# A change to a kernel

A Trainium2 kernel in raw Bass. Each change is traced through the code before it is run; then its result is given, and at the end why.

## The inputs

From the reference program:

~~~python
D_MODEL = 1024
BATCH = 1
SEQ = 256
DEPTH = 2
CHUNK = 64
CONV_CH = 512
CONV_WIDTH = 3
GLA_HEADS = 4
GLA_DK = 64
GLA_DV = 128
GLA_KW = GLA_HEADS * GLA_DK
GLA_VW = GLA_HEADS * GLA_DV
GATE_RANK = 16
GATE_NORMALIZER = 16.0
GATE_LOG_MIN = -1.0
MIX_WIDTH = CONV_CH + GLA_VW
IN_WIDTH = 3 * CONV_CH + 2 * GLA_KW + 2 * GLA_VW + GATE_RANK
IN_SPLITS = (
    CONV_CH,
    2 * CONV_CH,
    3 * CONV_CH,
    3 * CONV_CH + GLA_KW,
    3 * CONV_CH + 2 * GLA_KW,
    3 * CONV_CH + 2 * GLA_KW + GLA_VW,
    3 * CONV_CH + 2 * GLA_KW + 2 * GLA_VW,
)
D_FF = 2816
N_EXPERTS = 8
TOP_K = 2
D_FF_EXPERT = 2816
N_DENSE = (DEPTH + 1) // 2
N_MOE = DEPTH // 2
DEEPNORM_ALPHA = (2.0 * DEPTH) ** 0.25
DEEPNORM_BETA = (8.0 * DEPTH) ** -0.25
LN_EPS = 1e-5
RMS_EPS = 1e-6
N_A = DEPTH // 2
N_B = DEPTH - N_A
PLE_DIM = 256
FOX_HEADS = 16
FOX_HEAD_DIM = D_MODEL // FOX_HEADS
FOX_IN = 3 * D_MODEL + FOX_HEADS
FOX_GATE_BIAS = 3.0
MLA_HEADS = 16
QK_NOPE_DIM = 128
BLOCK_Q = 128
def setup_inputs(seed=0):
    out = dict(first_inputs(seed))
    for name, value in second_inputs(seed + 1).items():
        if name != "x":
            out[name + "_2"] = value
    return out
def setup_inputs(seed=0):
    import zlib
    import numpy as np
    out = dict(_drawn_inputs(seed))
    spreads = {}
    factors = {'gk_b': 8.0,
     'gla_norm_w': 5.828,
     'ple_b_gate_2': 8.0,
     'fox_b_f_2': 44.576,
     'mla_q_norm_2': 8.0,
     'kv_norm_2': 8.0}
    for name, (base, spread) in spreads.items():
        noise = np.random.default_rng([zlib.crc32(name.encode()), seed]).standard_normal(out[name].shape)
        drawn = base * np.exp(spread * noise) if base else spread * noise
        out[name] = __import__('jax').numpy.asarray(drawn.astype(out[name].dtype))
    for name, factor in factors.items():
        out[name] = (out[name] * factor).astype(out[name].dtype)
    return out
~~~

## The kernel

This version passes the check below. Parts that the changes do not touch are left out, as marked.

~~~python
from contextlib import ExitStack
from functools import partial
import numpy as np
import concourse.bass as bass
from concourse import mybir
F32 = mybir.dt.float32
F32R = mybir.dt.float32r
U32 = mybir.dt.uint32
ALU = mybir.AluOpType
ACT = mybir.ActivationFunctionType
AX = mybir.AxisListType
P = 128
S = 256
T = S // P
# ... lines 15 to 17 left out
CONV = 512
WIDTH = 3
EVEN = 112
HEADS = 4
DK = 64
DV = 128
CHUNK = 64
KW = HEADS * DK
VW = HEADS * DV
RANK = 16
C_B, C_C, C_H = 0, CONV, 2 * CONV
C_Q = 3 * CONV
C_K = C_Q + KW
C_V = C_K + KW
C_G = C_V + VW
C_LOW = C_G + VW
FF = 2816
FU = 256
NU = FF // FU
EXPERTS = 8
ALPHA = (2.0 * DEPTH) ** 0.25
LN_EPS = 1e-5
RMS_EPS = 1e-6
FOX_H = 16
FOX_D = 64
MLA_H = 16
NOPE = 128
ROPE = 64
VH = 128
QLORA = 384
KVLORA = 256
THETA = 10000.0
MASKED = -1e30
RW = 2
RD = 2
WSLOT = 4096
DSLOT = 2048
NEED_WIDE = 16
UNITS = 6
WCOLS = 512
RING = 6
WIDE_RING = 8
DOWN_RING = 4
def expert_pieces():
    order = []
    for e in range(2):
        for u in range(UNITS):
            order += [("both", e, u, q) for q in range(4)] if u == UNITS - 1 else \
                [(kind, e, u, q) for kind in ("gate", "up") for q in range(4)]
            behind = (e, u - 1) if u else ((0, UNITS - 1) if e else None)
            if behind:
                order += [("down", *behind, q) for q in range(unit_chunks(behind[1]))]
    return order + [("down", 1, UNITS - 1, q) for q in range(unit_chunks(UNITS - 1))]
def unit_chunks(u):
    return 2 if u == UNITS - 1 else 4
PIECES = expert_pieces()
PAIR = len(PIECES)
PIECE_AT = {piece: at for at, piece in enumerate(PIECES)}
UP_PIECES = [at for at, piece in enumerate(PIECES) if piece[0] != "down"]
DOWN_PIECES = [at for at, piece in enumerate(PIECES) if piece[0] == "down"]
PAIRS = 4
def unit_before(e, u):
    return (e, u - 1) if u else ((0, UNITS - 1) if e else None)
ADA_COLS = 2048
ADA_ROWS = 24
GLA_CHUNKS = (3, 4, 1, 2, 5, 0)
GROUP_0_WIDE = (2, 3, 4, 5)
GROUP_0_DOWN = (0, 1, 6, 7)
# ... lines 86 to 94 stand in the diff
GROUPS = len(HEAD_GROUPS)
PROBS = 4
CONST_COLS = {}
_col = 0
for _name, _w in (("ident", P), ("cum", P),
                  ("suffix", P), ("tri", P), ("ones", P), ("open", P), ("causal", P), ("slots", P), ("chunks", 2), ("experts", EXPERTS),
                  ("cos", T * ROPE // 2), ("sin", T * ROPE // 2), ("minushalf", T * HEADS), ("filled", 8)):
    CONST_COLS[_name] = (_col, _col + _w)
    _col += _w
NCONST = _col
def constants():
    c = np.zeros((P, NCONST), np.float32)
    j, i = np.meshgrid(np.arange(P), np.arange(P), indexing="ij")
    same = j // CHUNK == i // CHUNK
    def put(name, value):
        a, b = CONST_COLS[name]
        c[:, a:b] = value
    put("ident", j == i)
    put("cum", same & (j <= i))
    put("suffix", same & (j > i))
    put("tri", j <= i)
    put("ones", 1.0)
    put("causal", np.where(i <= j, 0.0, MASKED))
    put("chunks", np.arange(P)[:, None] // CHUNK == np.arange(2)[None, :])
    put("slots", np.arange(P)[None, :])
    put("experts", np.arange(EXPERTS)[None, :])
    half = ROPE // 2
    inv = np.float32(THETA) ** (-np.arange(half, dtype=np.float32) * np.float32(2.0 / ROPE))
    ang = np.arange(S, dtype=np.float32)[:, None] * inv[None, :].astype(np.float32)
    put("cos", np.cos(ang).reshape(T, P, half).transpose(1, 0, 2).reshape(P, T * half))
    put("sin", np.sin(ang).reshape(T, P, half).transpose(1, 0, 2).reshape(P, T * half))
    put("minushalf", -0.5)
    return c
class Tally:
    DELTA = {
        "start": dict(),
        "ada": dict(w=2),
        "adasum": dict(),
        "mod": dict(src=2),
        "turned": dict(),
        "modT": dict(),
        "tr8": dict(tg=4),
        "gla": dict(g=12, w=6, dve=2, pool=2, lo=24, lin=18),
        "out1": dict(w=2, acc=2, lo=8, lin=4),
        "out2": dict(w=4, acc=2, lo=16, lin=12),
        "ln": dict(dve=2, pool=2, free=1, src=2, ln=1),
        "trs8": dict(tg=4, act=4),
        "ffn": dict(g=2 * NU, tg=NU + 1, w=NU, d=NU, act=3 * NU + 1, lo=6 * NU),
        "moe": dict(lo=PAIR * PAIRS),
        "router": dict(g=4, act=1, dve=3),
        "kvdown": dict(w=1, dve=3, pool=2),
        "kvturn": dict(tg=2),
        "fox": dict(g=12 + GROUPS, tg=GROUPS, w=6, act=1 + GROUPS, dve=2, acc=4, free=4, lo=24, lin=18),
        "mla": dict(g=24 + 24 + GROUPS, tg=2 + 4 + GROUPS, w=7, act=2 + GROUPS, dve=3, pool=2, acc=8, free=8),
        "ple": dict(g=4, w=2, act=2, acc=2, lo=8),
    }
    def __init__(self):
        self.g = self.tg = self.w = self.d = self.act = self.dve = 0
        self.pool = self.acc = self.free = self.src = self.ln = self.lo = self.lin = 0
    def after(self, kind):
        new = Tally()
        e = self.DELTA[kind]
        new.g, new.tg = self.g + e.get("g", 0), self.tg + e.get("tg", 0)
# ... lines 158 to 181 left out
def build(nc, I, out):
# ... lines 183 to 208 left out
    with ExitStack() as ctx:
# ... lines 210 to 235 left out
        BIG = 2 * 4096
        ARENA = BIG + 15360 + 768
        arena = sb("arena", ARENA)
# ... lines 239 to 241 left out
        uh = split_tensor("u_hi", KD * S, arena_at)
# ... lines 243 to 311 left out
        z1 = hbuf[:, :].rearrange("p (t c) -> p t c", t=T)
# ... lines 313 to 321 left out
        proj = area(BIG + 6144, T, 3088)
        convw = area(BIG + 12320, WIDTH, CONV)
# ... lines 324 to 401 left out
        g_read = sem("g_read")
# ... lines 403 to 455 left out
        gla_normed = sem("gla_heads_normed")
        gla_silu = sem("gla_silu_ready")
        gla_y = sem("gla_half_ready")
        conv_cleared = sem("conv_first_rows_cleared")
        conv_shifted = sem("conv_rows_shifted")
# ... lines 461 to 485 left out
        hi_ready = sem("hi_ready")
# ... lines 487 to 587 left out
        def flat(ap):
            return {2: lambda a: a, 3: lambda a: a.rearrange("p a b -> p (a b)")}[len(ap.shape)](ap)
        def swiglu(arg):
            if arg == "dense":
                return I["ffn_w_gate"][0], I["ffn_w_up"][0], I["ffn_w_down"][0]
            name, i = arg
            w = I[f"{name}_w_in_2"][i]
            return w[:, 0:FF], w[:, FF:2 * FF], I[f"{name}_w_out_2"][i]
        block = ctx.enter_context(nc.Block())
        @block.sync
        def _(sp):
            released = []
            state_w = {"w": 0}
            def wait_slot(half=1):
                w = state_w["w"]
                if w >= RW:
                    s, v = released[w - RW]
                    if s is lo_ready and half == 0:
                        v -= 2
                    sp.wait_ge(s, v)
            def fill(view_k, kt, cols, freed_by):
                w = state_w["w"]
                dst = wide[w % RW][:, 0:kt * cols].rearrange("p (k c) -> p k c", k=kt)
                cut = (kt + 1) // 2
                wait_slot(0)
                sp.dma_start(dst[:, 0:cut], view_k[:, 0:cut]).then_inc(wide_full[w % RW], 16)
                wait_slot()
                sp.dma_start(dst[:, cut:kt], view_k[:, cut:kt]).then_inc(wide_full2[w % RW], 16)
                released.append(freed_by)
                state_w["w"] = w + 1
            def kview(w_ap):
                return w_ap.rearrange("(k p) c -> p k c", p=P)
            def ada_row(l, group, k):
                return kview(I["ada_w"][l])[:, k, group * ADA_COLS:(group + 1) * ADA_COLS]
            def fill_mini(l, i, group, k, used):
                if used:
                    sp.wait_ge(ada_used, ADA_ROWS * l + used)
                sp.dma_start(down[i % RD][:, :], ada_row(l, group, k)).then_inc(mini_full[i % RD], 16)
            def fill_ada(l):
                for i in range(2):
                    fill_mini(l, i, 0, GROUP_0_DOWN[i], 0)
                for h, k in enumerate(GROUP_0_WIDE):
                    w = state_w["w"]
                    wait_slot(h % 2)
                    full = (wide_full, wide_full2)[h % 2]
                    sp.dma_start(wide[w % RW][:, h % 2 * ADA_COLS:(h % 2 + 1) * ADA_COLS], ada_row(l, 0, k)) \
                        .then_inc(full[w % RW], 16)
                    if h % 2:
                        released.append((ada_used, ADA_ROWS * l + k + 1))
                        state_w["w"] = w + 1
                if l == 0:
                    sp.dma_start(con[:, :], I["con"]).then_inc(s_con, 16)
                for i in range(2, 4):
                    fill_mini(l, i, 0, GROUP_0_DOWN[i], i - 1)
            def mixer_half(l, c, half, n):
                w = state_w["w"]
                v = kview(I["w_in"][l])[:, :, GLA_CHUNKS[c] * 512:(GLA_CHUNKS[c] + 1) * 512] if c < 6 else \
                    kview(I["w_out"][l])[:, :, (c - 6) * 512:(c - 5) * 512]
                wait_slot(half)
                rows = slice(4 * half, 4 * half + 4)
                from_rows = rows if c < 6 else slice(4 - 4 * half, 8 - 4 * half)
                sp.dma_start(wide[w % RW][:, :].rearrange("p (k c) -> p k c", k=KD)[:, rows], v[:, from_rows]) \
                    .then_inc((wide_full, wide_full2)[half][w % RW], 16)
# ... lines 651 to 656 stand in the diff
                sp.dma_start(gv[:, :, 1], kview(up)[:, :, bass.ds(at, FU)]).then_inc(wide_full2[slot], 16)
            def load_down(dslot, dn, at):
                sp.dma_start(down[dslot][:, :].rearrange("p (f c) -> p f c", f=2),
                             dn[bass.ds(at, FU), :].rearrange("(f p) c -> p f c", p=P)).then_inc(down_full[dslot], 16)
            for index, (kind, arg, n, _) in enumerate(steps):
                behind_moe = index == MOE_AT + 3
                if kind == "ada":
                    fill_ada(arg)
                elif kind == "gla":
# ... lines 666 to 671 stand in the diff
                            fill_mini(arg, at, 2, at, 2 * KD + at - 1 if at >= 2 else 0)
                        else:
                            fill_mini(arg, 4 + at, 1 + at // KD, at % KD, (7, 8)[at] if at < 2 else 7 + at)
                elif kind == "out1" and arg[0] == "w_out":
                    pass
                elif kind in ("out1", "out2"):
                    name, i = arg
                    w_ap = {"w_out": I["w_out"], "fox": I["fox_w_o_2"], "mla": I["mla_w_o_2"]}[name][i]
                    v, kt = kview(w_ap), (KD if kind == "out1" else 2 * KD)
                    cols = WSLOT // kt
                    for c in range(D // cols):
                        fill(v[:, :, c * cols:(c + 1) * cols], kt, cols, (lo_ready, n.lo + 4 * c + 4))
                elif kind == "ffn":
                    gate, up, dn = swiglu(arg)
                    def step_in(j, c):
                        if j >= RW:
                            sp.wait_ge(lo_ready, up_pieces(c - RW, 3) + n.lo)
                        elif j and behind_moe:
                            sp.wait_ge(wide_full2[n.w % RW], NEED_WIDE * (n.w // RW + 1))
                        load_up((n.w + j) % RW, gate, up, c * FU)
                        if j:
                            down_in(j - 1, c - 1)
                    def down_in(j, c):
                        if j >= RD:
                            sp.wait_ge(lo_ready, down_pieces(c - RD, 1, NU) + n.lo)
                        elif n.lo:
                            sp.wait_ge(lo_ready, n.lo)
                            if arg == "dense":
                                sp.wait_ge(ada_used, ADA_ROWS)
                        load_down((n.d + j) % RD, dn, c * FU)
                    for c in range(3):
                        if c < RW:
                            wait_slot()
                            state_w["w"] += 1
                            released.append((lo_ready, n.lo + up_pieces(c, 3)))
                        step_in(c, c)
                    with sp.Fori(0, (NU - 3) // 2) as i:
                        for j in (3, 4):
                            step_in(j, i * 2 + j)
                    down_in(NU - 1, NU - 1)
                    for c in range(RW, NU):
                        released.append((lo_ready, n.lo + up_pieces(c, 3)))
                    state_w["w"] += NU - RW
                elif kind == "moe":
                    gates, ups, dns = I["moe_w_gate"][0], I["moe_w_up"][0], I["moe_w_down"][0]
                    sp.wait_ge(ada_used, ADA_ROWS * DEPTH)
                    def load_piece(p, at):
                        what, e, u, q = PIECES[at]
                        dst, full, j, ring = raw_piece(n, at)
                        same = DOWN_PIECES if what == "down" else UP_PIECES
                        before = p * PAIR + (same[j - ring] if j >= ring else same[j - ring] - PAIR)
                        sp.wait_ge(lo_ready, n.lo + (before + 1 if before >= 0 else (0 if j >= 4 or what == "down" else -4)))
                        if what == "down":
                            row = u * WCOLS + q * P
                            sp.dma_start(dst, dns[2 * p + e, row:row + P, :]).then_inc(full, 16)
                        elif what == "both":
                            halves = dst.rearrange("p (k h f) -> p k h f", k=2, h=2)
                            for h, part in enumerate((gates, ups)):
                                sp.dma_start(halves[:, :, h], kview(part[2 * p + e])[:, 2 * q:2 * q + 2, u * WCOLS:FF]) \
                                    .then_inc(full, 16)
                        else:
                            part = (gates if what == "gate" else ups)[2 * p + e]
                            sp.dma_start(dst.rearrange("p (k f) -> p k f", k=2),
# ... lines 735 to 766 left out
            for t in range(T):
                sp.wait_ge(src_ready, tallies[-1].src - T + t + 1)
                sp.dma_start(out[0, t * P:(t + 1) * P, :], x[:, t, :]).then_inc(s_out, 16)
            sp.wait_ge(s_out, 16 * T)
        @block.tensor
        def _(pe):
# ... lines 773 to 802 left out
            def attention(n, g0, tg0, norm0, scores_of, vcols, first_piece):
                filled = [j for j, _, _ in bank_filled(vcols)]
                for i in range(GROUPS + 3):
# ... lines 806 to 816 left out
                    if i >= 3:
# ... lines 818 to 827 left out
                        order = [(k, b) for k in range(len(heads)) for b in range(t + 1)] if vcols == VH else \
                            [(k, b) for pair in pairs for b in range(t + 1) for k in (pair, pair + 1)]
                        for k, b in order:
# ... lines 831 to 1492 left out
            for index, (kind, arg, n, before) in enumerate(steps):
# ... lines 1494 to 1565 left out
                elif kind == "gla":
# ... lines 1567 to 1596 left out
                    def turn_q_k():
                        pe.wait_ge(gla_scaled, T * (arg + 1))
                        for bank in range(2):
                            for j in range(2 * T):
                                a, t = divmod(j, T)
                                block = kinv[:, t, tok(a)] if bank else proj[:, t, C_Q + a * P:C_Q + (a + 1) * P]
# ... lines 1603 to 1612 left out
                    def chunk_state(c):
# ... lines 1614 to 1619 left out
                        for a in range(2):
                            last = mm(A[:, c % 2, a * KW:(a + 1) * KW], proj[r, t, C_K + a * P:C_K + (a + 1) * P],
                                      proj[r, t, C_V + a * KW:C_V + (a + 1) * KW], True, True)
                        last.then_inc(gla_kv, 1)
                    def heads_out(t):
                        pe.wait_ge(gla_state, 2 * arg + t + 1)
                        bank = A[:, 1 - t, :]
                        for h in range(HEADS):
                            mm(bank[:, tok(h)], stm[:, h % 2, T * (h // 2) + t, :],
                               proj[:, t, C_V + h * DV:C_V + (h + 1) * DV], h == 0, False)
# ... lines 1630 to 1638 left out
                    def between(c, q):
# ... lines 1640 to 1668 left out
                        if p == 22:
                            pe.wait_ge(g_read, n.g + 10)
                            for t in range(T):
                                pe.wait_ge(gla_y, T * arg + t + 1)
# ... lines 1673 to 1806 left out
        def _(act):
# ... lines 1808 to 1814 left out
            def evac(tg, dst, cols=4 * P, rows=P, func=ACT.Copy, scale=1.0):
                act.wait_ge(t_done, tg + 1)
                nc.scalar.activation(flat(dst), TB[0:rows, tg % 2, 0:cols], func, scale=scale).then_inc(t_evac, 1)
            def log_gate(g, dst, cols):
                act.wait_ge(g_done, g + 1)
                link(nc.scalar.activation(dst, G[:, g % 2, 0:cols], ACT.Abs))
                link(nc.scalar.activation(dst, dst, ACT.Exp, scale=-1.0))
                nc.scalar.activation(dst, dst, ACT.Ln, bias=1.0).then_inc(act_ready, 1)
# ... lines 1823 to 2053 left out
            def read_bank(g, dst, cols):
                act.wait_ge(g_done, g + 1)
                nc.scalar.activation(flat(dst), G[:, g % 2, 0:cols], ACT.Copy).then_inc(g_read, 1)
# ... lines 2057 to 2100 left out
            for index, (kind, arg, n, before) in enumerate(steps):
# ... lines 2102 to 2113 left out
                elif kind == "trs8":
# ... lines 2115 to 2123 left out
                    if next_kind == "ple":
                        act.wait_ge(ple_turned, plan[index + 1][1] + 1)
                        nc.scalar.activation(flat(pT), G[:, 1, :], ACT.Copy).then_inc(ple_turned_read, 1)
                    groups = 2
                    dst = uh[:, :].rearrange("p (k s) -> p k s", k=4 * groups)
                    for i in range(T * groups):
                        t, j = turn_order(i, groups, before)
                        act.wait_ge(t_done, n.tg + i + 1)
                        to = halfhv if before == "gla" and i < T else dst[:, 4 * j:4 * j + 4]
                        nc.scalar.activation(to[:, :, t * P:(t + 1) * P],
                                             TB[:, (n.tg + i) % 2, :].rearrange("p (k s) -> p k s", k=4), ACT.Copy) \
                            .then_inc(act_ready, 1)
                        if before == "gla" and i == 1:
                            mixer_out_piece(m, 4)
                            mixer_out_piece(m, 5)
                        if plan[index + 1][0] == "kvdown" and i == 1:
                            act.wait_ge(g_done, n.g)
                            for q in range(4):
                                dense_rounder(m)(0, 0, q)
                            latent_squares(0)
                elif kind == "out1" and arg[0] == "w_out":
                    for p in (6, 7):
                        mixer_out_piece(n, p)
                elif kind in ("out1", "out2"):
                    chunks = 2 if kind == "out1" else 4
                    for p in range(2, 4 * chunks):
                        c, q = divmod(p, 4)
                        w = n.w + c
                        if q % 2 == 0:
                            act.wait_ge((wide_full2 if q else wide_full)[w % RW], NEED_WIDE * (w // RW + 1))
                        if chunks == 2:
                            if p >= 6:
                                act.wait_ge(lin_used, n.lin + p - 5)
                        elif c < chunks - 1:
                            act.wait_ge(lin_used, n.lin + p - 1)
                        elif q >= 2:
                            act.wait_ge(lin_used, n.lin + p - 3)
                        nc.scalar.activation(out_tiles(chunks, c, q)[0][:, :],
                                             wide[w % RW][:, q * 1024:(q + 1) * 1024], ACT.Copy).then_inc(hi_ready, 1)
                elif kind == "tr8":
                    if plan[index + 1][0] == "mla":
                        kv_read(n, 0)
                    for i in range(2 * T):
                        t, j = divmod(i, 2)
                        act.wait_ge(t_done, n.tg + i + 1)
                        nc.scalar.activation(uT[:, 4 * j:4 * j + 4, t * P:(t + 1) * P],
                                             TB[:, (n.tg + i) % 2, :].rearrange("p (k s) -> p k s", k=4), ACT.Copy) \
                            .then_inc(t_evac, 1)
                elif kind == "gla":
                    def log_terms():
                        act.wait_ge(gla_logit, arg + 1)
                        terms = lsg.rearrange("p t c -> p (t c)")
                        link(nc.scalar.activation(terms, A[:, 1, :], ACT.Abs))
                        link(nc.scalar.activation(terms, terms, ACT.Exp, scale=-1.0))
                        nc.scalar.activation(terms, terms, ACT.Ln, bias=1.0).then_inc(gla_log, 1)
                    def exponentials(t):
                        act.wait_ge(gla_cum, T * arg + t + 1)
                        bank = A[:, 1 - t, :]
                        nc.scalar.activation(e3[:, t, 0:2 * KW], bank, ACT.Exp)
                        nc.scalar.activation(e3[:, t, 2 * KW:3 * KW], bank[:, 0:KW], ACT.Exp, scale=-1.0).then_inc(gla_exp, 1)
                    def squares(t):
                        act.wait_ge(gla_out, T * arg + t + 1)
                        for h in range(HEADS):
# ... lines 2187 to 2199 stand in the diff
                        linear(n, (p,), g_done, lambda c: n.g + 2 * c + 2)
                        if p == 2:
                            log_terms()
                        if p == 4:
                            act.wait_ge(gla_dec, arg + 1)
                            nc.scalar.activation(small[:, 52:60], A[:, 0, 0:8], ACT.Exp).then_inc(gla_dec_ready, 1)
                            exponentials(0)
                        if p == 5:
                            exponentials(1)
                        if p == 9:
                            for bank, dst in enumerate((gqT, gkT)):
                                act.wait_ge(gla_turned, 2 * arg + bank + 1)
                                nc.scalar.activation(flat(dst), A[:, bank, :], ACT.Copy).then_inc(gla_turns, 1)
                        if p == 17:
# ... lines 2214 to 2221 stand in the diff
                                nc.scalar.activation(proj[:, t, C_G:C_G + VW], gla_bank(4, t), ACT.Silu).then_inc(gla_silu, 1)
                    if arg == 0:
                        act.wait_ge(s_rout, 16)
                        nc.scalar.activation(rout_hi[:, :], routw[:, :], ACT.Copy).then_inc(rout_hi_ready, 1)
                    out = steps[index + 2][2]
# ... lines 2227 to 2232 stand in the diff
                    run_dense(n, tail_piece(index), late_order(index))
                elif kind == "moe":
                    act.wait_ge(dve_ready, n.dve)
                    full = act.value_load(crowded[0:1, 0:1], min_val=0, max_val=1)
                    next_piece = dense_rounder(steps[index + 3][2])
                    with act.If(full == 0):
                        run_packed(n, next_piece)
                    with act.Else():
                        with act.Fori(0, PAIRS) as i:
                            run_all(n, i)
                        act.wait_ge(moe_used, PAIRS * PAIR + RING)
                        for q in range(4):
                            next_piece(0, 0, q)
                elif kind == "router":
                    act.wait_ge(src_ready, n.src)
                    for t in range(T):
                        nc.scalar.activation(l_hi[t][:, :], src[:, t, :], ACT.Copy).then_inc(moe_src_hi, 1)
                    act.wait_ge(dve_ready, n.dve + 1)
                    nc.scalar.activation(e2, gap, ACT.Exp).then_inc(act_ready, 1)
                elif kind == "kvdown":
                    latent_squares(1)
                    act.wait_ge(kv_squared, T)
                elif kind == "kvturn":
                    evac(n.tg, ckvT)
                    evac(n.tg + 1, krT, S)
                elif kind == "fox":
                    act.wait_ge(s_attn, 64)
                    nc.scalar.activation(fgate_hi[:, :], fgate_raw, ACT.Copy).then_inc(gate_hi_ready, 1)
                    for p in (4, 5):
                        act.wait_ge(lin_used, n.lin + p - 3)
                        linear(n, (p,), g_done, None, head=True)
                    linear(n, range(6, 10), g_done, lambda c: n.g + 2 * c + 2)
                    act.wait_ge(gate_logits, 1)
                    nc.scalar.activation(gate_T, A[0:FOX_H, 2, 0:S], ACT.Copy).then_inc(gate_logits_read, 1)
                    linear(n, range(10, 12), g_done, lambda c: n.g + 2 * c + 2)
                    for t in range(T):
                        act.wait_ge(gate_done, t + 1)
                        last = nc.scalar.activation(flt[:, t, :], A[:, t, 0:FOX_H], ACT.Abs)
                    link(last)
                    link(nc.scalar.activation(flt, flt, ACT.Exp, scale=-1.0))
                    linear(n, range(12, 14), g_done, lambda c: n.g + 2 * c + 2)
                    nc.scalar.activation(flt, flt, ACT.Ln, bias=1.0).then_inc(act_ready, 1)
                    linear(n, range(14, 18), g_done, lambda c: n.g + 2 * c + 2)
                    act.wait_ge(gate_summed, 1)
                    nc.scalar.activation(nc_parts[:, :], A[:, 2, 0:S], ACT.Copy, scale=-1.0).then_inc(gate_turned, 1)
                    linear(n, range(18, 24), g_done, lambda c: n.g + 2 * c + 2)
                    attention(n, steps[index + 1][2], n.tg, 0, True)
                elif kind == "mla":
                    for t in range(T):
                        act.wait_ge(dq_done, t + 1)
                        nc.scalar.activation(hbuf[:, t * QLORA:(t + 1) * QLORA], A[:, t, 0:QLORA], ACT.Square,
                                             accum_out=ssq[:, t, 0:1]).then_inc(act_ready, 1)
                    kv_read(n, 1)
                    evac(n.tg, cqT[:, 0:2, :])
                    evac(n.tg + 1, cqT[:, 2, :], S)
                    for c in range(4):
                        g = n.g + 24 + 6 * c + 2
                        act.wait_ge(g_read, g)
                        for h in range(4):
                            read_bank(g + h, qnT[:, 4 * c + h, :], S)
                    for j in range(4):
                        evac(n.tg + 2 + j, qrT[:, 2 * j:2 * j + 2, :])
                    attention(n, steps[index + 1][2], n.tg + 6, GROUPS, False)
# ... lines 2296 to 2417 left out
        def _(dve):
# ... lines 2419 to 2424 left out
            def copy_out(g, dst, cols, scale=None):
                dve.wait_ge(g_done, g + 1)
                if scale is None:
                    V.tensor_copy(flat(dst), G[:, g % 2, 0:cols]).then_inc(g_read, 1)
                else:
                    V.tensor_scalar(dst, G[:, g % 2, 0:cols], scale, None, ALU.mult).then_inc(g_read, 1)
# ... lines 2431 to 2439 left out
            def rope(dst, lo, hi, cos, sin, t1):
                half = ROPE // 2
                link(V.tensor_tensor(t1, hi, sin, ALU.mult))
                link(V.tensor_tensor(dst[0], lo, cos, ALU.mult))
                link(V.tensor_tensor(dst[0], dst[0], t1, ALU.subtract))
                link(V.tensor_tensor(t1, lo, sin, ALU.mult))
                link(V.tensor_tensor(dst[1], hi, cos, ALU.mult))
                return V.tensor_tensor(dst[1], dst[1], t1, ALU.add)
# ... lines 2448 to 2981 left out
            for index, (kind, arg, n, before) in enumerate(steps):
# ... lines 2983 to 2996 left out
                elif kind == "gla":
# ... lines 2998 to 3001 left out
                                                    op0=ALU.min, op1=ALU.subtract))
                        V.tensor_scalar(gk.rearrange("p t c -> p (t c)"), terms, 1.0 / 16.0, -1.0, ALU.mult, ALU.max) \
                            .then_inc(gla_gk, 1)
                    def scaled(t):
                        dve.wait_ge(g_read, n.g + t + 1)
                        dve.wait_ge(gla_exp, T * arg + t + 1)
                        q, k = proj[:, t, C_Q:C_Q + KW], proj[:, t, C_K:C_K + KW]
                        V.scalar_tensor_tensor(out=q, in0=q, scalar=DK ** -0.5, in1=e3[:, t, 0:KW],
                                               op0=ALU.mult, op1=ALU.mult)
                        link(V.tensor_tensor(kinv[:, t, :], k, e3[:, t, 2 * KW:3 * KW], ALU.mult))
                        V.tensor_tensor(k, k, e3[:, t, KW:2 * KW], ALU.mult).then_inc(gla_scaled, 1)
                    def masked(f):
                        dve.wait_ge(gla_scores, 2 * arg + f + 1)
                        V.tensor_tensor(stm[:, f], A[:, f, :].rearrange("p (h i) -> p h i", h=HEADS),
                                        C("cum").unsqueeze(1).to_broadcast([P, HEADS, P]), ALU.mult).then_inc(gla_masked, 1)
                    def states(c):
                        dve.wait_ge(gla_kv, 3 * arg + c + 1)
                        dve.wait_ge(gla_dec_ready, arg + 1)
                        for f in range(2):
                            r = slice(DK * f, DK * f + DK)
                            for a in range(2):
                                kv = A[r, c % 2, a * KW + f * DV:a * KW + (f + 1) * DV]
                                if c == 0:
                                    last = V.tensor_copy(state[r, 0, a, f * DV:(f + 1) * DV], kv)
                                else:
                                    last = V.scalar_tensor_tensor(out=state[r, c, a, f * DV:(f + 1) * DV],
                                                                  in0=state[r, c - 1, a, f * DV:(f + 1) * DV],
                                                                  scalar=dec[r, c // 2, a, c % 2:c % 2 + 1], in1=kv,
                                                                  op0=ALU.mult, op1=ALU.add)
                        return last
                    def mean_square(t):
                        dve.wait_ge(gla_squares, T * arg + t + 1)
                        V.tensor_scalar(ve[:, t, 0:HEADS], ssq[:, t, 0:HEADS], 1.0 / DV, RMS_EPS,
                                        ALU.mult, ALU.add).then_inc(dve_ready, 1)
                    def normed(t):
                        dve.wait_ge(pool_ready, n.pool + t + 1)
                        y = src[:, t, CONV:CONV + VW]
                        for h in range(HEADS):
                            last = V.scalar_tensor_tensor(out=y[:, h * DV:(h + 1) * DV], in0=A[:, 1 - t, h * DV:(h + 1) * DV],
                                                          scalar=rstd[:, t, h:h + 1], in1=gnw, op0=ALU.mult, op1=ALU.mult)
                        last.then_inc(gla_normed, 1)
                    def conv_rows():
                        link(V.memset(z1[0:1, 0, :], 0.0))
                        V.memset(proj[0:2, 0, C_H:C_H + CONV], 0.0).then_inc(conv_cleared, 1)
                    def conv_term(back):
                        z = (proj[:, :, C_C:C_C + CONV], z1, proj[:, :, C_H:C_H + CONV])[back]
                        to = (proj[:, :, C_B:C_B + CONV], z1, proj[:, :, C_H:C_H + CONV])[back]
                        if back == 0:
                            dve.wait_ge(g_read, n.g + 8)
                        else:
                            dve.wait_ge(conv_cleared, arg + 1)
                            dve.wait_ge(conv_shifted, 96 * (arg + 1))
                        V.tensor_tensor(to, z, convw[:, WIDTH - 1 - back, :].unsqueeze(1).to_broadcast([P, T, CONV]),
                                        ALU.mult).then_inc(conv_scaled, 1)
                    def conv_add(back):
                        dve.wait_ge(conv_scaled, 3 * arg + back + 1)
                        if back == 2:
                            dve.wait_ge(gla_conv_read, T * arg + 1)
                        total = proj[:, :, C_B:C_B + CONV]
                        V.tensor_tensor(total, total, (z1, proj[:, :, C_H:C_H + CONV])[back - 1], ALU.add) \
                            .then_inc(gla_conv_read, 1)
                    def between(c, q):
# ... lines 3064 to 3072 stand in the diff
                            scaled(1)
                        if p == 10:
                            link(V.memset(state, 0.0))
                            conv_rows()
                        if p == 11:
                            masked(0)
                            masked(1)
                        if p == 13:
                            link(states(0))
                            states(1).then_inc(gla_state, 1)
                        if p == 15:
                            dve.wait_ge(gla_state, 2 * arg + 1)
                            states(2).then_inc(gla_state, 1)
                        if p == (8 if arg else 14):
                            sum_rows(arg, 1, A[:, 2, :])
                        if arg and p == 16:
                            sum_rows(arg, 2, A[:, 3, :])
                        if p == 18:
                            dve.wait_ge(s_gla, 32 * (arg + 1))
                            conv_term(0)
                            mean_square(0)
                        if p == 19:
                            mean_square(1)
# ... lines 3096 to 3104 stand in the diff
                                dve.wait_ge(gla_normed, T * arg + t + 1)
                                V.tensor_tensor(y, y, proj[:, t, C_G:C_G + VW], ALU.mult).then_inc(gla_y, 1)
                        if p == 24:
                            for at in range(4):
                                out_rest(at)
                            for i in range(T):
                                lower_half("trs8", steps[index + 1][2], i, 2, "gla")
                    def out_rest(p):
                        out = steps[index + 2][2]
                        c, q = divmod(p, 4)
                        hi, lo = mixer_out_tiles(c, q)
                        dve.wait_ge(hi_ready, out.lo + p + 1)
                        V.tensor_tensor(lo[:, :], wide[(out.w + c) % RW][:, q * 1024:(q + 1) * 1024], hi[:, :].bitcast(F32),
                                        ALU.subtract).then_inc(lo_ready, 1)
                    def read_out(c, b):
                        at = GLA_CHUNKS[c]
                        dst = proj[:, b, at * 512:(at + 1) * 512]
                        if at == 2:
                            dve.wait_ge(g_read, n.g + 4 + b + 1)
                            zc = proj[:, b, C_C:C_C + CONV]
                            return V.tensor_tensor(zc, gla_bank(c, b), zc, ALU.mult)
                        if at == 5:
                            dve.wait_ge(gla_silu, T * arg + b + 1)
                            return V.tensor_copy(nmax[0:1, b:b + 1], dst[0:1, 0:1])
                        if at == 0:
                            dve.wait_ge(gla_conv_read, T * arg + T)
                            return V.tensor_tensor(src[:, b, 0:CONV], gla_bank(c, b), dst, ALU.mult)
                        return V.tensor_copy(dst, gla_bank(c, b))
                    linear(n, 6, read_out, between=between)
                    if arg == 0:
                        sum_rows(arg, 2, A[:, 3, :])
                    for at in (4, 5):
                        out_rest(at)
                    for i in range(T, 2 * T):
                        lower_half("trs8", steps[index + 1][2], i, 2, "gla")
                    for at in (6, 7):
                        out_rest(at)
                    if arg == 0:
                        dve.wait_ge(rout_hi_ready, 1)
                        V.tensor_tensor(rout_lo[:, :], routw[:, :], rout_hi[:, :].bitcast(F32), ALU.subtract) \
                            .then_inc(rout_lo_ready, 1)
                elif kind == "ln" and before == "moe":
                    pass
                elif kind == "ln" and woven(index):
                    woven_norm(index, arg, n, before)
                elif kind == "ln":
                    for t in range(T):
                        if before != "ffn":
                            dve.wait_ge(acc_done, n.acc - 1 + t)
                        y = residual(arg, n, before, t, True)
                        moments(arg, t, y)
                        dve.wait_ge(s_ln, 32 * (n.ln + 1))
                        normalize(n, t, y)
                        if t == 0 and index + 1 < len(plan) and plan[index + 1][0] == "adasum":
                            sum_rows(plan[index + 1][1], 0, G[:, 0, :])
                    dve.wait_ge(src_ready, n.src + 2)
                elif kind == "ffn":
                    run_dense(n, partial(early_rest, index + 2) if split_in_tail(index) else None, partial(latent, steps[KV_AT][2]) if index == KV_AT + 1 else None,
                              arg == "dense", late_order(index), index == MOE_AT + 3)
                elif kind == "moe":
                    dve.wait_ge(dve_ready, n.dve)
                    full = dve.value_load(crowded[0:1, 0:1], min_val=0, max_val=1)
                    next_rest = resters(steps[index + 3][2], NU, 0, True)
# ... lines 3168 to 3330 left out
~~~

## The check

Each version is built for the chip and then run in the instruction-level simulator with its race detector on. The run must end, and the outputs must be finite and agree with the reference within bounds. A version can fail by a data race, a semaphore race, a deadlock, NaN or inf, wrong values, a read of memory that it has not written, or a refusal by the build. The simulator fills memory that was never written with NaN and refuses most reads of bytes that still belong to an earlier tile.

## Change 1, to the kernel above

~~~diff
--- before.py
+++ after.py
@@ -86,9 +86,11 @@
 ADA_AT = (1, 3, 4, 5, 6, 8, 10, 12, 14, 15, 17, 18, 19, 21, 22, 23)
 FOX_CHUNKS = (4, 0, 1, 2, 3, 5)
 ADA_AT_LATER = (3, 4, 5, 6, 8, 10, 12, 14)
+CONV_AT = 16
 def mixer_loads(at):
     order = [(4 * (c - 2) + 2 * h, 0, ("chunk", c, h)) for c in range(8) for h in range(2)]
     order += [(at[i - 2] if i >= 2 else -4 + i, 1, ("ada", i, 0)) for i in range(len(at))]
+    order += [(CONV_AT, 2, ("conv", 0, 0))]
     return [load for _, _, load in sorted(order, key=lambda item: item[:2])]
 MIXER_LOADS = (mixer_loads(ADA_AT), mixer_loads(ADA_AT_LATER))
 HEAD_GROUPS = [(0, range(4 * m, 4 * m + 4)) for m in range(4)] + [(1, range(2 * m, 2 * m + 2)) for m in range(8)]
@@ -651,6 +653,13 @@
                 if half:
                     released.append((lo_ready, n.lo + 4 * c + 4))
                     state_w["w"] = w + 1
+            def shift_rows(n):
+                z, z2 = proj[:, :, C_C:C_C + CONV], proj[:, :, C_H:C_H + CONV]
+                sp.wait_ge(g_read, n.g + 8)
+                for by, dst in ((1, z1), (2, z2)):
+                    sp.dma_start(dst[by:by + EVEN], z[0:EVEN]).then_inc(conv_shifted, 16)
+                    sp.dma_start(dst[by + EVEN:P], z[EVEN:P - by]).then_inc(conv_shifted, 16)
+                    sp.dma_start(dst[0:by, 1, :], z[P - by:P, 0, :]).then_inc(conv_shifted, 16)
             def load_up(slot, gate, up, at):
                 gv = wide[slot][:, :].rearrange("p (k h f) -> p k h f", k=KD, h=2)
                 sp.dma_start(gv[:, :, 0], kview(gate)[:, :, bass.ds(at, FU)]).then_inc(wide_full[slot], 16)
@@ -666,6 +675,8 @@
                     for what, at, half in MIXER_LOADS[arg]:
                         if what == "chunk":
                             mixer_half(arg, at, half, n)
+                        elif what == "conv":
+                            shift_rows(n)
                         elif arg:
                             if at < 2:
                                 sp.wait_ge(lo_ready, n.lo)
@@ -2187,13 +2198,6 @@
                             last = nc.scalar.activation(hT[:, t * VW + h * DV:t * VW + (h + 1) * DV], A[:, 1 - t, h * DV:(h + 1) * DV], ACT.Square,
                                                         accum_out=ssq[:, t, h:h + 1])
                         last.then_inc(gla_squares, 1)
-                    def shift_rows():
-                        z, z2 = proj[:, :, C_C:C_C + CONV], proj[:, :, C_H:C_H + CONV]
-                        act.wait_ge(g_read, n.g + 8)
-                        for by, dst in ((1, z1), (2, z2)):
-                            act.dma_start(dst[by:by + EVEN], z[0:EVEN]).then_inc(conv_shifted, 16)
-                            act.dma_start(dst[by + EVEN:P], z[EVEN:P - by]).then_inc(conv_shifted, 16)
-                            act.dma_start(dst[0:by, 1, :], z[P - by:P, 0, :]).then_inc(conv_shifted, 16)
                     act.wait_ge(gla_low, arg + 1)
                     nc.scalar.activation(glowT[0:RANK, :], G[0:RANK, 0, 0:S], ACT.Copy).then_inc(gla_low_T, 1)
                     for p in range(2, 24):
@@ -2214,8 +2218,6 @@
                             squares(0)
                         if p == 18:
                             squares(1)
-                        if p == 19:
-                            shift_rows()
                         if p == 21:
                             for t in range(T):
                                 act.wait_ge(g_done, n.g + 8 + t + 1)
@@ -2227,6 +2229,7 @@
                     mixer_out_piece(out, 0)
                     mixer_out_piece(out, 1)
                     act.wait_ge(gla_conv_read, T * (arg + 1))
+                    act.wait_ge(gla_y, T * (arg + 1))
                     mixer_out_piece(out, 2)
                     mixer_out_piece(out, 3)
                 elif kind == "ffn":
@@ -3064,9 +3067,6 @@
                         p = 4 * c + q
                         if p == 3:
                             gates()
-                        if p == 23:
-                            conv_add(1)
-                            conv_add(2)
                         if p == 6:
                             scaled(0)
                         if p == 7:
@@ -3096,9 +3096,11 @@
                             normed(0)
                         if p == 20:
                             normed(1)
-                        if p == 22:
                             conv_term(1)
                             conv_term(2)
+                        if p == 21:
+                            conv_add(1)
+                            conv_add(2)
                         if p == 22:
                             for t in range(T):
                                 y = src[:, t, CONV:CONV + VW]
~~~

### Trace

1. The hunks in order.
- `CONV_AT = 16` adds one tuple `(16, 2, ("conv", 0, 0))` to both load lists.
- SP gains `shift_rows(n)`: a wait on `g_read`, then six DMAs from C_C into `z1` (hbuf) and C_H, each adding 16 to `conv_shifted`.
- The SP loop gains a branch for `"conv"`.
- ACT loses `shift_rows` and its call at p 19.
- ACT gains a wait on `gla_y` before out pieces 2 and 3.
- DVE moves `conv_add(1)`, `conv_add(2)` from p 23 to p 21.
- DVE moves `conv_term(1)`, `conv_term(2)` from p 22 to p 20.

2. Names and shapes. `proj`, `z1`, `g_read` and `conv_shifted` are defined outside the engine blocks, so SP can see them. With by=1: rows 1..112 come from 0..111, rows 113..127 from 112..126, and row 0 of t=1 from row 127 of t=0. With by=2: 2..113 from 0..111, 114..127 from 112..125, and 0..1 of t=1 from 126..127. Counts on both sides match, all operands are SBUF, and no dtype cast appears. A plain copy on SP is a legal HWDGE use.

3. Position in the SP list. Chunk keys are 4(c-2)+2h: chunk 5 has 12 and 14, chunk 6 has 16 and 18, chunk 7 has 20 and 22. The conv tuple has the same first key as chunk 6 half 0 but rank 2, so it follows that load. In list 0 the ada keys are `at[i-2]`: i=11 has key 15, i=12 has key 17. The order is therefore ..., ada 11, chunk 6 half 0, conv, ada 12, chunk 6 half 1. In list 1 the last ada key is at most 12. The sort uses `item[:2]`, and the tuple unpacks as what="conv", so the new branch is taken before `elif arg`.

4. Can SP be stuck before conv on something DVE gives only after p 20? Chunk 6 half 0 waits for the entry of chunk 4, (lo_ready, n.lo+20), less 2 for half 0: n.lo+18, reached when piece 17 is lowered. Ada 11 waits `ada_used` at 7+11=18, that is eight group-0 rows and rows 0..9; row 9 stands at p 15. Neither count asks for DVE's p 20. The PE lines that use the rows are left out, but their schedule `ADA_AT` puts them at or before p 15.

5. Can the wait `g_read >= n.g + 8` hold SP for ever? Eight reads are two per chunk for c=0..3. The old `conv_term(0)` at p 18 comes with z finished, and `scaled(0)` at p 6 waits on DVE's own first read; so DVE issues `read_out(c)` before piece 4c+6, and `read_out(3)` before p 18. That needs PE to finish chunk 3 (pieces up to 15), whose wide data were loaded at keys 4 and 6. Ada 12, now behind conv, is consumed at p 19, later than the read. Chunk 6 half 1 is for `out1`. No ring of waits closes.

6. DVE now blocks at p 20 in `conv_term(1)` for `conv_shifted >= 96*(arg+1)`. Six DMAs of 16 give 96 for arg=0 and 192 for arg=1. SP reaches them by the events of steps 4 and 5, all before DVE's p 20. Chunk 5's halves (keys 12, 14) are already issued, so PE and ACT can continue. The DVE stall costs time only.

7. Semaphore order. All six DMAs share `conv_shifted`, and the skill page on DMA warns that intermediate values say nothing about which bytes landed. The waiter asks for the whole total of everything issued so far, so any completion order is fine. Layer 1's increments follow `g_read` at its n.g+8, a DVE increment that comes after DVE's wait for 96. No later increment can fill an earlier wait.

8. Does the DMA read finished z? `read_out` with at == 2 writes `zc` on DVE and its increment is the `g_read` count; count n.g+8 covers b=0 and b=1. `conv_term(0)` at p 18 only reads C_C and writes C_B, so it may run beside the DMA reads.

9. Do the moved DMAs meet the cleared rows? `conv_rows` at p 10 clears row 0 of `z1` t=0 and rows 0..1 of C_H t=0. The DMAs start at row 1 and row 2 for t=0 and write low rows only for t=1. The sets are disjoint, and `conv_cleared` is waited for before the terms.

10. The DMAs used to follow `squares(1)` in ACT's order; now they may run beside `squares(0)` and `squares(1)`, which write `hT[:, t * VW + ...]`, 1024 columns. Is `hT` the same memory as hbuf? Its definition is left out. The printed order of the earlier version helps: DVE cleared `z1[0:1, 0, :]` at p 10 and squares wrote all rows of hT columns 0..511 at p 17. On one base those squares would destroy the zeros that `conv_term(1)` reads, and token 0 would be wrong. So hT does not start at hbuf's base. An odd overlap cannot be excluded from the printed lines, though nothing suggests one.

11. Could `stm`, `state`, `gqT` or another GLA buffer live in C_H or z1, still read by `heads_out` at p 15 or 16? Their areas are in lines left out. C_H is a proper part of `proj`, an area of 6176 columns placed at BIG+6144, with convw right behind it at BIG+12320; BIG+6144 columns lie before it and 2272 after convw. No printed line puts another buffer inside proj.

12. DVE at p 20 and 21. `normed(1)` writes src, then term 1 scales `z1` and term 2 scales C_H in place, raising `conv_scaled` to 3*arg+3. `conv_add(1)` waits 3*arg+2, `conv_add(2)` waits 3*arg+3 and `gla_conv_read` T*arg+1, raised by add 1. The last value is T*arg+2. `read_out` for at == 0 waits exactly that, and it comes after chunk 5, later than p 21.

13. Moving the adds ahead of p 22 weakens `gla_conv_read`: formerly it came after the `gla_y` multiply, which reads C_G. The one printed ACT wait that leaned on it guards out pieces 2 and 3; there `act.wait_ge(gla_y, T * (arg + 1))` is added. gla_y is raised T times a layer at p 22, so the value is reachable; ACT's silu at p 21 comes earlier, so no cycle. Pieces 0 and 1 had no such wait before either.

14. ACT also lost `wait_ge(g_read, n.g + 8)`. What follows: silu at p 21 waits `g_done` n.g+9 and n.g+10 before reading its bank and writes C_G, which neither z nor the DMAs touch. The waits on both gla semaphores then cover the out pieces: DVE signals gla_conv_read after it has waited for all six DMAs, so their reads of C_C and writes are finished too.

15. Weighing. No hang, count error or unordered pair appears in the printed lines. The riskiest new access is the early DMA into `z1` and C_H beside heads and squares. Its source is closed by `sp.wait_ge(g_read, n.g + 8)` and its readers by the 96 wait; only hidden aliasing could spoil it. The added `gla_y` wait restores the order that moving the adds removed. The forecast is a pass.

Verdict before the run: it passes the check (chance of passing: 82 in 100).

### Result

The version passed the check. It also gave the right result on a Trainium2 chip.

## Why change 1 passed

A near version failed with a data race:

~~~text
RaceCondition: Single-core race (core 0)
WRITE(w_hi3_64) without proper synchronization with prior op READ(arena) which is DVE instruction #93, but this WRITE is only synchronized with DVE instructions through #90.
Prior Instruction I-19727 : DVE TensorTensor wait:S[gla_heads_normed]>=2 out=[dt.float32@arena_set+5632:[[24320, 128], [1, 512]]] in=[dt.float32@arena_set+5632:[[24320, 128], [1, 512]], dt.float32@arena_set+19984:[[24320, 128], [1, 512]]] op=AluOpType.mult  update:S[gla_half_ready]++1
[cut]
~~~

From that version to this one:

~~~diff
--- before.py
+++ after.py
@@ -2230,4 +2230,5 @@
                     mixer_out_piece(out, 1)
                     act.wait_ge(gla_conv_read, T * (arg + 1))
+                    act.wait_ge(gla_y, T * (arg + 1))
                     mixer_out_piece(out, 2)
                     mixer_out_piece(out, 3)
~~~

Moving `conv_add(1)` and `conv_add(2)` from p 23 to p 21 weakens `gla_conv_read`. Formerly its last increment followed the p 22 products on DVE, so ACT's `act.wait_ge(gla_conv_read, T * (arg + 1))` also covered their reads. After the move it does not. The added `act.wait_ge(gla_y, T * (arg + 1))` restores the cover, because `gla_y` is raised by those products.

The near version lacks only that line. Its message names the unprotected DVE product: it waits for `gla_heads_normed` >= 2 and raises `gla_half_ready`. The conflicting write to `w_hi3_64` is ordered with DVE only through #90, while the product is #93. The operand at 19984 is C_G of t = 1: 8192 + 6144 + 3088 + 2560.

The write is likely ACT's out piece 2 or 3 landing on C_G, since src must still survive for the transposes; the tile's address is not printed. The deciding rule, that a wait covers only what precedes the increment it meets, comes from the code and the message.

The moved DMAs hold by `sp.wait_ge(g_read, n.g + 8)` before them and the full count `96 * (arg + 1)` after.

The trace in hindsight. The forecast was right. Step 13 decided it: it saw that the earlier adds weaken `gla_conv_read` and that the `gla_y` wait replaces the lost order, which the near run confirms. Recounted: 18 lowered pieces for chunk 6 half 0, row 9 at p 15, six DMAs giving 96 per layer, and 2272 columns after convw all stand. Steps 4, 10 and 11 rested partly on left-out lines (PE's row uses, the base of `hT`, buffer areas). The pass settles the doubts about hidden overlap with `hT` and the GLA buffers as far as the race detector and values reach. Step 11's doubt was apt in kind: the near run likely shows an out tile inside proj, though a writer that step did not list.

To carry over. When work that raises a semaphore moves earlier on its engine, list every waiter of that semaphore and check which later reads it had also been covering; each then needs another cover, such as a wait on its own increment, before their bytes are overwritten.
